# A change to a kernel

A Trainium2 kernel in raw Bass. Each change is traced through the code before it is run; then its result is given, and at the end why.

## The inputs

From the reference program:

~~~python
D_MODEL = 1024
BATCH = 1
SEQ = 256
DEPTH = 2
GRID_W = 64
CTX_LEN = 256
HEAD_DIM = 64
MIX_WIDTH = D_MODEL
RET_WIDTH = MIX_WIDTH // 4
SSD_WIDTH = MIX_WIDTH // 2
NA_WIDTH = MIX_WIDTH - RET_WIDTH - SSD_WIDTH
RET_HEADS = RET_WIDTH // HEAD_DIM
RET_DK = HEAD_DIM
SSD_HEADS = SSD_WIDTH // HEAD_DIM
SSD_HEADDIM = HEAD_DIM
SSD_GROUPS = 2
SSD_STATE = 64
SSD_CONV = 3
NA_HEADS = NA_WIDTH // HEAD_DIM
NA_WIN_ROWS = 8
NA_WIN_COLS = 16
NA_QBLOCK_COLS = 16
NA_KEY_COLS = NA_QBLOCK_COLS + NA_WIN_COLS
SCAN_CHUNK = 128
N_EXPERTS = 16
N_GROUPS = 4
EXPERTS_PER_GROUP = N_EXPERTS // N_GROUPS
TOP_K = 2
D_EXPERT = D_MODEL // 2
ROPE_BASE = 10000.0
EPS = 1e-6
IN_COLS = 4 * RET_WIDTH + 2 * SSD_WIDTH + 2 * SSD_GROUPS * SSD_STATE + 2 * SSD_HEADS + 3 * NA_WIDTH
SSD_XBC = SSD_WIDTH + 2 * SSD_GROUPS * SSD_STATE
SSD_XB = SSD_WIDTH + SSD_GROUPS * SSD_STATE
kernel_name = "hybrid_prefix_retention_ssd_natten_moe"
~~~

The reference program's inputs, by name, type and shape:

~~~text
x: float32 [1, 256, 1024]
c: float32 [1, 1024]
ctx: float32 [1, 256, 1024]
c_ctx: float32 [1024]
w_mod: float32 [2, 1024, 6144]
b_mod: float32 [2, 6144]
norm_mix: float32 [2, 1024]
norm_ffn: float32 [2, 1024]
w_in: float32 [2, 1024, 3088]
w_out: float32 [2, 1024, 1024]
ret_decay_f: float32 [2, 4]
ret_decay_b: float32 [2, 4]
ssd_conv_w: float32 [2, 3, 768]
ssd_conv_b: float32 [2, 768]
ssd_dt_bias_f: float32 [2, 8]
ssd_dt_bias_b: float32 [2, 8]
ssd_a_log_f: float32 [2, 8]
ssd_a_log_b: float32 [2, 8]
ssd_d: float32 [2, 8]
ssd_norm: float32 [2, 512]
na_q_norm: float32 [2, 64]
na_k_norm: float32 [2, 64]
na_rpb: float32 [2, 4, 15, 31]
router_w: float32 [1024, 16]
router_b: float32 [16]
w_gate: float32 [2, 16, 1024, 512]
w_up: float32 [2, 16, 1024, 512]
w_down: float32 [2, 16, 512, 1024]
~~~

## The kernel

This version passes the check below. Parts that the changes do not touch are left out, as marked.

~~~python
from contextlib import ExitStack
from dataclasses import dataclass
import math
import numpy as np
import concourse.bass as bass
from concourse import mybir
F32 = mybir.dt.float32
U32 = mybir.dt.uint32
I32 = mybir.dt.int32
ALU = mybir.AluOpType
ACT = mybir.ActivationFunctionType
AX = mybir.AxisListType
P = 128
D = 1024
KD = D // P
DEPTH = 2
GRID = 64
CTX = 256
SEQ = 256
TOK = CTX + SEQ
NT = TOK // P
HD = 64
RET_H, SSD_H, NA_H = 4, 8, 4
# ... lines 24 to 40 left out
C_ID, C_LE, C_GT, C_GE, C_LT, C_ONE, C_DRET = (P * i for i in range(7))
C_COS = 7 * P
C_SIN = C_COS + 128
C_TRI = C_SIN + 128
C_IOTA = C_TRI + 16
C_TOK = C_IOTA + P
C_FOLD = C_TOK + 4
N_CONST = C_FOLD + 32
L_BMOD, L_NMIX, L_NFFN, L_CW, L_CB = 0, 48, 56, 64, 82
N_COLP = 88
R_DTB, R_DEC, R_D, R_NQK, R_NORM = 0, 16, 40, 48, 560
N_ROWP = 1072
def shape_constants():
    c = np.zeros((P, N_CONST), np.float32)
    u = np.arange(P)[:, None]
    v = np.arange(P)[None, :]
    c[:, C_ID:C_ID + P] = u == v
    c[:, C_LE:C_LE + P] = u <= v
    c[:, C_GT:C_GT + P] = u > v
    c[:, C_GE:C_GE + P] = u >= v
    c[:, C_LT:C_LT + P] = u < v
    c[:, C_ONE:C_ONE + P] = 1.0
    c[:, C_DRET:C_DRET + P] = SCALE * (1.0 + (u == v))
    inv = (1.0 / (10000.0 ** (np.arange(16, dtype=np.float32) / 16))).astype(np.float32)
    for n in range(2):
        t = np.arange(P) + n * P
        for axis, pos in enumerate((t // GRID, t % GRID)):
            ang = pos[:, None].astype(np.float32) * inv
            for half in range(2):
                at = n * 64 + axis * 32 + half * 16
                c[:, C_COS + at:C_COS + at + 16] = np.cos(ang)
                c[:, C_SIN + at:C_SIN + at + 16] = np.sin(ang) * (1 if half else -1)
    i = np.arange(4)
    c[:, C_TRI:C_TRI + 16] = (i[None, :] < i[:, None]).reshape(1, 16)
    c[:, C_IOTA:C_IOTA + P] = v
    c[:, C_TOK:C_TOK + 4] = u + P * i[None, :] - NO_TOKEN
    c[:, C_FOLD:C_FOLD + 32] = u % 32 == np.arange(32)[None, :]
    return c
def trunk(nc, ins, out):
    x, ctx_in = ins["x"], ins["ctx"]
    es = ExitStack()
    with es:
        sems = {}
        def S(name):
            if name not in sems:
                sems[name] = es.enter_context(nc.semaphore(name))
            return sems[name]
        def per_layer(name, l):
            T = len(tiles(l))
            jobs = in_jobs(l)
            a, d = emptied(jobs, len(jobs))
            table = {
                "mod_pe": mod_units(l), "mod_row": mod_units(l), "in_pe": len(jobs), "in_act": a, "in_dve": d, "out_pe": N_OUT * T, "res_dve": N_OUT * T,
                "a_sq": NT, "a_hn": NT, "a_tr": KD, "a_evac": KD // 2, "a_evac_dve": KD // 2, "f_sq": T, "f_hn": T, "f_tr": KD, "f_evac": KD // 2, "f_evac_dve": KD // 2,
                "conv_dve": 6, "conv_act": 6, "x_tr": 5, "x_evac": 5, "ret_tr": NT, "ret_evac": NT, "rope": 2,
                "na_sq": NT, "na_ss": NT, "na_norm": NT, "naT_tr": NT, "naT_evac": NT,
                "rf_dve": T + 1, "rb_pool": T + 1, "seg_pe": T + 1, "e_act": T + 1,
                "vw_dve": 6, "st_pe": 6, "h_dve": 6, "mix_tr": KD, "mixT": KD,
                "diag0": len(segs(l)), "row0": len(segs(l)), "diag1": len(segs(l)), "row1": len(segs(l)),
                "ld_rowp": 16, "ld_bias": 16, "ld_nvw": 16, "nv_pe": NT, "nv_act": NT // 2,
            }
            table.update(dict.fromkeys(("sc_pe", "sl_dve", "mret_dve", "v_pool", "y_pe", "comb_dve", "dx_pool", "yz_dve",
                                        "yss_act", "gn_ms", "gn_rs", "na_out"), T))
            table.update(dict.fromkeys(("mf_dve", "mb_pool", "diag_pe"), 2 * T))
            table.update(dict.fromkeys(("s_pe", "mx_dve", "p_act", "pt_pe", "pt_dve", "pv_pe"), NA_H * T))
            table.update({"turn_pe": KD, "turn_act": KD, "f_stored": 16, "chosen_dve": 1, "pos_pe": 1, "rounds_dve": 1, "order_dve": 1})
            table.update(dict.fromkeys(("mod_turned", "mod_evac", "modA", "pad_zero", "na_ms", "na_rs",
                                        "dt_abs", "dt_ln", "nA_act", "loga", "cum_pe", "ex_act", "row0_pe",
                                        "row1_pe", "rt_pe", "rt_act", "rt_tr", "rt_sig"), 1))
            table.update(dict.fromkeys(("a_ms", "a_rs", "f_ms", "f_rs"), 2))
            return table[name]
        def upto(name, l, n):
            return n + sum(per_layer(name, m) for m in range(l))
        def sb(name, *shape):
            return es.enter_context(nc.sbuf_tensor(name, [P, *shape], F32))
        h = sb("h", NT, D)
        featT = sb("featT", KD, TOK)
        tokA = sb("tokA", NT, D)
        ring = sb("ring", 2, SLOT)
        const = sb("const", N_CONST)
        colp = sb("colp", DEPTH, N_COLP)
        condT = sb("condT", KD, 2)
        silT = sb("silT", KD, 32)
        mod = sb("mod", DEPTH, 48, 2)
        modA = sb("modA", DEPTH, 2, KD, 2)
        rw = sb("rw", KD + 1, NE)
        rb = sb("rb", NE)
        stat = sb("stat", 24)
        stat2 = sb("stat2", 24)
        pw = sb("pw", 64)
        zero8 = sb("zero8", KD)
        slot_i = es.enter_context(nc.sbuf_tensor("slot_i", [P, 2], U32))
        rounds = es.enter_context(nc.sbuf_tensor("rounds", [P, 2 * DEPTH], I32))
        order_i = es.enter_context(nc.sbuf_tensor("order_i", [P, NE], I32))
        ARENA = 30368
        arena = sb("arena", ARENA)
        cursor = [0]
        def carve(*shape):
            n = int(np.prod(shape))
            at = cursor[0]
            cursor[0] += n
            assert cursor[0] <= ARENA
            v = arena[:, at:at + n]
            if len(shape) == 2:
                v = v.rearrange("p (a b) -> p a b", a=shape[0])
            elif len(shape) == 3:
# ... lines 147 to 170 left out
        xpad = carve(6, 2, CTX + 2)
# ... lines 172 to 195 left out
        bias = carve(NA_H, 6, GRID)
# ... lines 197 to 211 left out
        rows = tokA.rearrange("p t d -> p (t d)")
        buffers = [slots[2], slots[3], ring[:, 1, :], slots[4], slots[5], ring[:, 0, :], featT.rearrange("p k c -> p (k c)"), rows]
# ... lines 214 to 255 left out
        ps = es.enter_context(nc.psum_tensor("ps", [P, 8, 512], F32))
        ident = const[:, C_ID:C_ID + P]
# ... lines 258 to 330 left out
        def mod_copy(l, u):
            if l > 0 and u < mods_in_scan(l):
                return tokA[:, u % 4, 768:768 + mod_width(l)]
            at = 512 * (u % 4)
            return featT.rearrange("p k c -> p (k c)")[:, at:at + mod_width(l)]
# ... lines 336 to 350 left out
        def static_pieces():
            p = []
            for l in range(DEPTH):
                if l == 0:
                    p += [("mod", *q) for q in STREAMS[0]]
                p += [("in", l, n) for n in range(N_IN)]
                p += [("mod", *q) for q in STREAMS[l + 1]]
# ... lines 358 to 367 left out
        def use_of(piece):
            kind, l, n = piece
            if kind == "mod":
# ... lines 371 to 463 left out
        def _(sp):
# ... lines 465 to 481 left out
            def layer_rows(l):
                rp = ins["rowp"]
                sp.dma_start(rowp, bass.AP(rp.tensor, l * N_ROWP, [[0, P], [1, N_ROWP]])).then_inc(S("ld_rowp"), 16)
                sp.dma_start(bias.rearrange("p a b c -> p (a b c)"), ins["bias"][l]).then_inc(S("ld_bias"), 16)
            for l in range(DEPTH):
                nt = len(tiles(l))
                mine = [q for q in static_pieces() if l == (max(stream_of(q) - 1, 0) if q[0] == "mod" else q[1])]
                if l > 0:
                    sp.wait_ge(S("up_pe"), (first + R) * NE)
                for m, piece in enumerate(mine):
# ... lines 492 to 500 left out
                    if piece == ("mod", *STREAMS[l + 1][3]):
# ... lines 502 to 553 left out
                        p = i * (N_TURN // 3) + n // 3
                        now, behind = expert_at(p), expert_at(p + (NE - 1))
                        load_behind(n, i * (N_TURN // 3), now)
                        load_behind(n + 1, i * (N_TURN // 3), now)
                        load_behind(n + 2, i * (N_TURN // 3), behind)
                last = expert_at(NE - 1)
                sp.wait_ge(S("gate_pe"), first * NE + more * NE + (NE - 1))
                load_expert(last, 2)
            sp.wait_ge(S("no_row"), 16 * DEPTH)
            for t in range(2):
                sp.wait_ge(S("h_end"), summed(DEPTH - 1, first, R, 1 - t))
                sp.dma_start(out[P * t:P * t + P, :], h[:, 2 + t, :]).then_inc(S("stored"), 16)
            sp.wait_ge(S("stored"), 32)
        @block.tensor
        def _(pe):
            mm = nc.tensor.matmul
            tr = nc.tensor.transpose
            pe.wait_ge(S("ld_const"), 16)
            def piece(q, w=512):
                return slots[slot_of(q)][:, 0:KD * w].rearrange("p (k c) -> p k c", k=KD)
            def turn_mod(l, u):
                w = mod_width(l)
                for f in range(w // P):
                    c = 2 * (u * w // P + f)
                    i = mm(mod_columns(l)[:, c:c + 2], mod_copy(l, u)[:, P * f:P * f + P],
                           const[:, C_FOLD:C_FOLD + 2], start=True, stop=True)
                return i
            def mod_unit(l, u):
                n, c = divmod(u * mod_width(l), 512)
                q = ("mod", *STREAMS[l][n])
                if c == 0:
                    pe.wait_ge(S(f"piece{slot_of(q)}"), landed(q))
                if u >= mod_lag(l):
                    pe.wait_ge(S("mod_row"), upto("mod_row", l, u - mod_lag(l) + 1))
                    turn_mod(l, u - mod_lag(l))
                for k in range(KD):
                    g = 32 * (k % 4)
                    i = mm(mod_row(l, u)[g:g + 32, :], silT[:, k, :], piece(q)[:, k, c:c + mod_width(l)],
                           start=k < 4, stop=k >= 4)
                i.then_inc(S("mod_pe"), 1)
            def mod_end(l):
                n = mod_units(l)
                pe.wait_ge(S("mod_row"), upto("mod_row", l, n))
                for u in range(n - mod_lag(l), n):
                    i = turn_mod(l, u)
                i.then_inc(S("mod_turned"), 1)
            def modulation(l):
                pe.wait_ge(S("sil"), 1)
                for u in range(mod_units(l)):
                    mod_unit(l, u)
# ... lines 604 to 609 stand in the diff
                    pe.wait_ge(S("row1"), upto("row1", l, len(segs(l))))
                for k in blocks:
                    if k >= 4:
                        name = which + ("_evac" if k % 2 == 0 else "_evac_dve")
                        pe.wait_ge(S(name), upto(name, l, (k - 4) // 2 + 1))
                    for j, t in enumerate(ts):
                        i = tr(ps[:, 1 + k % 4, P * t:P * t + P], tokA[:, t, P * k:P * k + P], ident)
# ... lines 617 to 624 stand in the diff
                        w = IN_PIECES[p][2]
                        W = piece(("in", l, p), w)
                    if n == 0 or jobs[n - 1][0] != name and kind != "fold":
                        pe.wait_ge(S(f"piece{slot_of(('in', l, p))}"), landed(("in", l, p)))
                    if n >= 4:
                        a, d = emptied(jobs, n - 3)
                        pe.wait_ge(S("in_act"), upto("in_act", l, a))
                        if d:
                            pe.wait_ge(S("in_dve"), upto("in_dve", l, d))
                    bank = ps[:, n % 4, :]
                    if kind == "f":
# ... lines 636 to 641 stand in the diff
                        for k in range(KD):
                            g = 32 * (k % 4)
                            o = mm(bank[g:g + 32, :], W[:, k, 240:272], featT[:, k, :], start=k < 4, stop=k >= 4)
                    elif kind == "fold":
                        pe.wait_ge(S("in_act"), upto("in_act", l, emptied(jobs, 3)[0]))
                        for t in range(NT):
                            o = mm(bank[:, 16 * t:16 * t + 16], dtT[:, P * t:P * t + P], FOLD16, start=True, stop=True)
                    else:
                        lo, hi = cols_needed(l, name, i)
                        for k in range(KD):
                            o = mm(bank[:, lo:hi], featT[:, k, P * i:P * i + P], W[:, k, lo:hi],
                                   start=k == 0, stop=k == KD - 1)
                    o.then_inc(S("in_pe"), 1)
                    if (name, i) == ("na_qk", 1):
                        turn_scan_operands(l)
                    if (name, i) == ("ret_vg", 1):
                        decay_sums(l)
                    if (name, i) == ("z", tiles(l)[len(tiles(l)) // 2 - 1]):
                        turn_na_operands(l)
            def turn_scan_operands(l):
                pe.wait_ge(S("in_dve"), upto("in_dve", l, dve_jobs_done(l, "ret_qk", NT - 1)))
                for n, f in enumerate((4, 0, 1, 2, 3)):
                    pe.wait_ge(S("conv_act"), upto("conv_act", l, {4: 1, 5: 2}.get(f, f + 3)))
                    if n >= 2:
                        pe.wait_ge(S("x_evac"), upto("x_evac", l, n - 1))
                    src = BCT[:, 0, :] if f == 4 else xT[:, f, :]
                    for t in range(NT):
                        i = tr(ps[:, 4 + n % 2, P * t:P * t + P], src[:, P * t:P * t + P], ident)
                    i.then_inc(S("x_tr"), 1)
                for t in range(NT):
                    full = t in tiles(l)
                    if t >= 2:
                        pe.wait_ge(S("rope"), upto("rope", l, t - 1))
                        pe.wait_ge(S("ret_evac"), upto("ret_evac", l, t - 1))
                    for b in range(0 if full else 2, 4):
                        i = tr(ps[:, 6 + t % 2, P * b:P * b + P], qk[:, t, P * b:P * b + P], ident)
                    i.then_inc(S("ret_tr"), 1)
            def turn_na_operands(l):
                jobs = in_jobs(l)
                pe.wait_ge(S("in_dve"), upto("in_dve", l, emptied(jobs, len(jobs))[1]))
                pe.wait_ge(S("ret_evac"), upto("ret_evac", l, NT))
                for t in range(NT):
                    full = t in tiles(l)
                    pe.wait_ge(S("na_norm"), upto("na_norm", l, t + 1))
                    if t >= 2:
                        pe.wait_ge(S("naT_evac"), upto("naT_evac", l, t - 1))
                    for b in range(0 if full else 2, 4):
                        i = tr(ps[:, 6 + t % 2, P * b:P * b + P], nqk[:, t, P * b:P * b + P], ident)
                    i.then_inc(S("naT_tr"), 1)
            def decay_sums(l):
# ... lines 692 to 717 left out
            def scan_tile(l, n, t):
# ... lines 719 to 731 left out
                c = slice(P * t, P * t + P)
                for g in range(2):
                    s = slice(64 * g, 64 * g + 64)
                    mm(ps[:, 6 + g, 0:P], BCT[s, 0, c], BCT[s, 1, c], start=True, stop=True)
                for r in range(RET_H):
                    s = slice(64 * (r % 2), 64 * (r % 2) + 64)
# ... lines 738 to 743 left out
                for d in dirs_of(t):
                    pe.wait_ge(S("h_dve"), upto("h_dve", l, 6))
                    for g in range(2):
                        s = slice(64 * g, 64 * g + 64)
# ... lines 748 to 750 left out
                    for r in range(RET_H):
                        s = slice(64 * (r % 2), 64 * (r % 2) + 64)
# ... lines 753 to 784 left out
            def na_values(l, ts):
                pe.wait_ge(S("ld_nvw"), upto("ld_nvw", l, 16))
                for t in ts:
                    for k in range(KD):
                        i = mm(ps[:, 6 + t // 2, 256 * (t % 2):256 * (t % 2) + 256], featT[:, k, P * t:P * t + P], nvw[:, k, :],
                               start=k == 0, stop=k == KD - 1)
                    i.then_inc(S("nv_pe"), 1)
            def attention(l):
                un = att_units(l)
                pe.wait_ge(S("comb_dve"), upto("comb_dve", l, len(tiles(l))))
                def scores(n):
                    t, hd = un[n]
                    s = slice(64 * (hd % 2), 64 * (hd % 2) + 64)
                    keys = TOK if t >= 2 else CTX
# ... lines 799 to 803 left out
                    if lat:
                        j = 2 - 2 * (t - 2)
                        pe.wait_ge(S("ld_bias"), upto("ld_bias", l, 16))
                        i = mm(ps[:, n % 2, CTX:TOK], ident, bias[:, hd, j:j + 4, :], start=False, stop=True)
                    i.then_inc(S("s_pe"), 1)
                def turn(n):
# ... lines 810 to 814 left out
                    for b in range(nk):
                        i = tr(ps[:, 2 + n % 2, P * b:P * b + P], Pm[:, n % 2, P * b:P * b + P], ident)
# ... lines 817 to 844 left out
            def output(l):
                ts = tiles(l)
                pe.wait_ge(S("na_out"), upto("na_out", l, len(ts)))
                for k in range(KD):
                    if k >= 2:
                        pe.wait_ge(S("mixT"), upto("mixT", l, k - 1))
                    for t in ts:
                        i = tr(ps[:, 6 + k % 2, P * t:P * t + P], tokA[:, t, P * k:P * k + P], ident)
# ... lines 853 to 860 left out
                for t in ts:
                    for half in range(N_OUT):
# ... lines 863 to 865 left out
                        for k in range(KD):
                            i = mm(ps[:, 4 + n % 2, :], featT[:, k, P * t:P * t + P], piece(p)[:, k, :],
# ... lines 868 to 870 left out
            def gate_rows(l, which):
                pe.wait_ge(S(f"diag{which}"), upto(f"diag{which}", l, len(segs(l))))
                if which == 1:
                    pe.wait_ge(S("row0"), upto("row0", l, len(segs(l))))
                for seg in segs(l):
                    for hf in range(2):
                        i = mm(ps[:, 2 * seg + hf, :], ONE, diag[:, seg, 512 * hf:512 * hf + 512],
                               start=True, stop=True)
                i.then_inc(S(f"row{which}_pe"), 1)
            def router(l):
                ts = tiles(l)
                pe.wait_ge(S("f_evac"), upto("f_evac", l, KD // 2))
                pe.wait_ge(S("f_evac_dve"), upto("f_evac_dve", l, KD // 2))
# ... lines 884 to 886 left out
                for k in range(KD):
                    g = 32 * (k % 4)
                    i = mm(ps[g:g + 32, 0, P * ts[0]:TOK], rw[:, k:k + 2, :], featT[:, k, P * ts[0]:TOK],
# ... lines 890 to 896 left out
            def turn_back(l):
                for k in range(KD):
# ... lines 899 to 902 left out
                    for t in tiles(l):
                        i = tr(ps[:, 4 + k % 4, P * t:P * t + P], featT[:, k, P * t:P * t + P], ident)
# ... lines 905 to 911 left out
            def experts(l):
# ... lines 913 to 922 left out
                def turn_x(r, u):
# ... lines 924 to 926 left out
                    for k in range(KD):
                        o = tr(ps[:, 5 + k // 4, P * (k % 4):P * (k % 4) + P], gathered[u % 2][:, P * k:P * k + P], ident)
# ... lines 929 to 955 left out
                def turn_h(r, q):
# ... lines 957 to 959 left out
                    for b in range(plan.columns(q) // P):
                        o = tr(ps[:, 2, P * b:P * b + P], hp[:, P * b:P * b + P], ident)
# ... lines 962 to 985 left out
                    o.then_inc(S("dn_pe"), 1)
                def turn_slots(r):
                    pe.wait_ge(S("row_steps"), r.all * 23 + (n_round * 4 + 26))
                    pe.wait_ge(S("who_dve"), r.heads + (len(units) + 1))
                    for j in range(2):
                        for i in range(T):
                            c = P * (T * j + i)
                            o = tr(ps[:, 7, c:c + P], slot_gate[:, j, i, :], ident)
                    o.then_inc(S("join_pe"), 1)
                def join(r, q):
                    j = plan.joined.index(q)
                    pe.wait_ge(S("slots_act"), n_round + 1)
                    pe.wait_ge(S("y_dve"), r.all * NE + (q + 1))
                    for i in range(T):
                        for half in range(2):
                            s = slice(64 * half, 64 * half + 64)
                            o = mm(joined_sum(i)[:, 512 * half:512 * half + 512], slot_rows[s, j, i, :],
                                   Yb[s, q % 2, 0:512], start=j == 0, stop=j == 1)
                        if j == 1:
                            o.then_inc(S("join_pe"), 1)
                pe.wait_ge(S("row1"), upto("row1", l, len(segs(l))))
                pe.wait_ge(S("turn_act"), upto("turn_act", l, KD))
                for u in range(2):
                    who(round_of(l, rounds_run[-1], 0), u)
                first, R = load_rounds(pe, l)
                rounds_run.append(R)
                with pe.Fori(0, R) as n_round:
                    r = round_of(l, first, n_round)
                    pe.wait_ge(S("round_dve"), r.all + (l + 1))
                    turn_x(r, 0)
                    for q in range(NE):
                        wide(r, q, 0)
                        if q > 0:
                            turn_h(r, q - 1)
                        wide(r, q, 1)
                        u = plan.unit_of(q)
                        if plan.opens(q) and u + 1 < len(units):
                            turn_x(r, u + 1)
                        if plan.opens(q):
                            if plan.joined and u + 1 == len(units):
                                pe.wait_ge(S("slots_act"), n_round + 1)
                            who(r, u + 2)
                        if q == NE - 1:
                            turn_h(r, q)
                        if q > 0:
                            down(r, q - 1)
                        if plan.joined and q == NE - 4:
                            turn_slots(r)
                    down(r, NE - 1)
                    for q in plan.joined:
# ... lines 1036 to 1042 stand in the diff
                attention(l)
                output(l)
                gate_rows(l, 1)
                norm_transpose(l, "f", tiles(l))
                router(l)
                turn_back(l)
                places(l)
                experts(l)
        @block.scalar
        def _(act):
            A = nc.scalar.activation
            chain = [0]
            def link(ins):
                chain[0] += 1
                ins.then_inc(S("act_chain"), 1)
                act.wait_ge(S("act_chain"), chain[0])
            rounds_run = {}
            act.wait_ge(S("ld_cond"), 16)
            act.wait_ge(S("zeroed"), 1)
            A(silT[:, :, 0:2], condT[:, :, :], ACT.Silu).then_inc(S("sil"), 1)
            def mod_rows(l, units):
                for u in units:
                    act.wait_ge(S("mod_pe"), upto("mod_pe", l, u + 1))
                    A(mod_copy(l, u), mod_row(l, u), ACT.Identity).then_inc(S("mod_row"), 1)
            def square_rows(l, which, ts):
                for t in ts:
                    if which == "a" and l > 0:
                        act.wait_ge(S("h_end"), summed(l - 1, *rounds_run[l - 1], NT - 1 - t))
                    elif which == "f":
                        act.wait_ge(S("res_dve"), upto("res_dve", l, N_OUT * (t - ts[0] + 1)))
                    A(tokA[:, t, :], h[:, t, :], ACT.Square, accum_out=stat[:, t:t + 1]).then_inc(S(which + "_sq"), 1)
# ... lines 1074 to 1079 stand in the diff
                        c = slice(CTX * seg, CTX * seg + CTX)
                        i = A(featT[:, k, c], ps[:, 1 + k % 4, c], ACT.Identity,
                              scale=modA[:, l, m, k, seg:seg + 1], bias=mod[:, l, 24 * m + k, seg:seg + 1])
                    i.then_inc(S(which + "_evac"), 1)
            def project(l):
                jobs = in_jobs(l)
                act.wait_ge(S("pad_zero"), upto("pad_zero", l, 1))
                for n, (name, kind, i, eng) in enumerate(jobs):
                    if eng != "A":
                        continue
                    if (name, i) == ("ret_vg", 0):
                        convolved(l)
                        softplus(l)
                        turn_scan_operands(l)
                        na_norm(l)
                    if (name, i) == ("z", tiles(l)[0]):
                        act.wait_ge(S("cum_pe"), upto("cum_pe", l, 1))
                        A(EX, ps[:, 4, 0:288], ACT.Exp).then_inc(S("ex_act"), 1)
                    act.wait_ge(S("in_pe"), upto("in_pe", l, n + 1))
                    bank = ps[:, n % 4, :]
                    if kind == "f":
                        if l < DEPTH - 1 or i != 5:
                            A(xpad[:, i, :, 1:CTX + 1], heads(bank, 2), ACT.Identity).then_inc(S("in_act"), 1)
                        else:
                            A(xpad[:, i, 1, 1:CTX + 1], bank[:, CTX:TOK], ACT.Identity).then_inc(S("in_act"), 1)
                    elif kind == "dt":
                        A(dtT, bank, ACT.Identity).then_inc(S("in_act"), 1)
                    elif name == "ret_vg":
                        o = A(ret(XV[:, i, :], HD).rearrange("p g (j c) -> p j g c", j=2),
                              bank[:, 0:256].rearrange("p (j g c) -> p j g c", j=2, g=2), ACT.Identity)
                        if i in tiles(l):
                            o = A(tokA[:, i, 0:256], bank[:, 256:512], ACT.Silu)
                        o.then_inc(S("in_act"), 1)
                    else:
                        A(tokA[:, i, 256:768], bank, ACT.Silu).then_inc(S("in_act"), 1)
                    if (name, i) == ("z", tiles(l)[len(tiles(l)) // 2 - 1]):
                        turn_na_operands(l)
            def convolved(l):
                for n, f in enumerate((4, 5, 0, 1, 2, 3)):
                    act.wait_ge(S("conv_dve"), upto("conv_dve", l, n + 1))
                    dst = xT[:, f, :] if f < 4 else BCT[:, f - 4, :]
                    if f == 5 and l == DEPTH - 1:
                        dst = dst[:, CTX:TOK]
                    A(dst, dst, ACT.Silu).then_inc(S("conv_act"), 1)
            def na_norm(l):
                for t in range(NT):
                    lo = 0 if t in tiles(l) else 256
                    act.wait_ge(S("in_dve"), upto("in_dve", l, dve_jobs_done(l, "na_qk", t)))
                    if t > 0:
                        act.wait_ge(S("na_ss"), upto("na_ss", l, t))
                    A(sq[:, lo:512], nqk[:, t, lo:512], ACT.Square).then_inc(S("na_sq"), 1)
            def turn_scan_operands(l):
                for n, f in enumerate((4, 0, 1, 2, 3)):
# ... lines 1133 to 1136 left out
                    A(dst, src, ACT.Identity).then_inc(S("x_evac"), 1)
                for t in range(NT):
                    lo = 0 if t in tiles(l) else 2
                    act.wait_ge(S("ret_tr"), upto("ret_tr", l, t + 1))
                    A(retT[:, lo:4, P * t:P * t + P], heads(ps[:, 6 + t % 2, :], 4)[:, lo:4, :],
                      ACT.Identity).then_inc(S("ret_evac"), 1)
            def turn_na_operands(l):
                for t in range(NT):
                    lo = 0 if t in tiles(l) else 2
                    act.wait_ge(S("naT_tr"), upto("naT_tr", l, t + 1))
                    A(naT[:, lo:4, P * t:P * t + P], heads(ps[:, 6 + t % 2, :], 4)[:, lo:4, :],
                      ACT.Identity).then_inc(S("naT_evac"), 1)
            def softplus(l):
# ... lines 1150 to 1152 left out
                link(A(dta[:, :, :], dta[:, :, :], ACT.Exp, scale=-1.0))
                A(dta[:, :, :], dta[:, :, :], ACT.Ln, bias=1.0).then_inc(S("dt_ln"), 1)
# ... lines 1155 to 1178 left out
            def na_values(l):
                for b in range(NT // 2):
                    act.wait_ge(S("nv_pe"), upto("nv_pe", l, 2 * b + 2))
                    A(nav[:, 2 * b:2 * b + 2, :], heads(ps[:, 6 + b, :], 2), ACT.Identity).then_inc(S("nv_act"), 1)
            def attention(l):
                for n, (t, hd) in enumerate(att_units(l)):
                    keys = TOK if t >= 2 else CTX
# ... lines 1186 to 1188 left out
                    A(Pm[:, n % 2, 0:keys], ps[:, n % 2, 0:keys], ACT.Exp, bias=nmx[:, n:n + 1],
                      accum_out=nsum[:, n:n + 1]).then_inc(S("p_act"), 1)
                    mod_rows(l + 1, mod_at(l + 1, "unit", n))
            def mixT(l):
                ts = tiles(l)
                lo, hi = P * ts[0], P * ts[-1] + P
                for k in range(KD):
                    act.wait_ge(S("mix_tr"), upto("mix_tr", l, k + 1))
                    A(featT[:, k, lo:hi], ps[:, 6 + k % 2, lo:hi], ACT.Identity).then_inc(S("mixT"), 1)
            def gate_rows(l, which):
                act.wait_ge(S(f"row{which}_pe"), upto(f"row{which}_pe", l, 1))
                for seg in segs(l):
                    A(grow[:, seg, :], flat(2 * seg, 1024), ACT.Identity).then_inc(S(f"row{which}"), 1)
            def affinities(l):
# ... lines 1203 to 1205 left out
                A(affT[:, P * ts[0]:TOK], ps[:, 0, P * ts[0]:TOK], ACT.Identity).then_inc(S("rt_act"), 1)
# ... lines 1207 to 1210 left out
            def turn_back(l):
                ts = tiles(l)
                act.wait_ge(S("f_tr"), upto("f_tr", l, KD))
                sigmoids(l)
                for k in range(KD):
                    act.wait_ge(S("turn_pe"), upto("turn_pe", l, k + 1))
                    A(tokA[:, ts[0]:NT, P * k:P * k + P], heads(ps[:, 4 + k % 4, :], NT)[:, ts[0]:NT, :],
                      ACT.Identity).then_inc(S("turn_act"), 1)
                act.wait_ge(S("turn_act"), upto("turn_act", l, KD))
                act.dma_start(rows_in[l].rearrange("(t p) d -> p t d", p=P), tokA[:, ts[0]:NT, :]
                              ).then_inc(S("f_stored"), 16)
            def experts(l):
# ... lines 1223 to 1228 left out
                def turned_x(r, u):
# ... lines 1230 to 1232 left out
                    A(XT[:, u % 2, :, :], heads(flat(5, 1024), KD), ACT.Identity).then_inc(S("xT_act"), 1)
# ... lines 1234 to 1239 left out
                def turned_h(r, q):
# ... lines 1241 to 1245 left out
                    A(H_[:, 0:n, :], heads(ps[:, 2, 0:P * n], n), ACT.Identity).then_inc(S("hT_act"), 1)
# ... lines 1247 to 1259 left out
                with act.Fori(0, R) as n_round:
# ... lines 1261 to 1263 left out
                    for q in range(NE):
# ... lines 1265 to 1274 left out
                        if plan.joined and q == NE - 4:
                            act.wait_ge(S("join_pe"), n_round * 3 + 1)
                            A(slot_rows.rearrange("p j t s -> p (j t s)"), ps[:, 7, :], ACT.Identity).then_inc(S("slots_act"), 1)
                    if not plan.joined:
                        store(r, NE - 1)
                    for i in range(0 if plan.joined else T):
                        t = t0 + i
                        act.wait_ge(S(f"back{2 * i % 4}"), backs(l, 2 * i, first, n_round))
                        A(tokA[:, t, :], back[2 * i % 4], ACT.Identity, scale=gate2[:, 1, t:t + 1]).then_inc(S("half_act"), 1)
# ... lines 1284 to 1295 left out
                gate_rows(l, 0)
                square_rows(l, "f", tiles(l))
                gate_rows(l, 1)
                norm_evac(l, "f", tiles(l))
                affinities(l)
                turn_back(l)
                experts(l)
        @block.vector
        def _(dve):
            V = nc.vector
            chain = [0]
            def link(ins):
                chain[0] += 1
                ins.then_inc(S("dve_chain"), 1)
                dve.wait_ge(S("dve_chain"), chain[0])
            def after(ins, name, l, n):
                ins.then_inc(S(name), 1)
                dve.wait_ge(S(name), upto(name, l, n))
            def modulation(l):
                dve.wait_ge(S("ld_colp"), 16 * DEPTH)
                dve.wait_ge(S("mod_turned"), upto("mod_turned", l, 1))
                parts = []
                for m in sorted({m for m, _ in STREAMS[l]}):
                    mine = [n for n, q in enumerate(STREAMS[l]) if q[0] == m]
                    b = 4 * STREAMS[l][mine[0]][1]
                    parts.append((m, b, b + 4 * len(mine), 4 * mine[0]))
                cols = heads(mod_columns(l), 48)
                for m, lo, hi, at in parts:
                    i = V.tensor_tensor(mod[:, m, lo:hi, :], cols[:, at:at + hi - lo, :],
                                        spread(colp[:, m, L_BMOD + lo:L_BMOD + hi], 2), ALU.add)
                after(i, "mod_evac", l, 1)
                for m, lo, hi, at in parts:
                    for which, c in ((0, L_NMIX), (1, L_NFFN)):
                        b = 24 * which + 8
                        if lo <= b < hi:
                            i = V.scalar_tensor_tensor(modA[:, m, which, :, :], mod[:, m, b:b + 8, :], 1.0,
                                                       spread(colp[:, m, c:c + 8], 2), ALU.add, ALU.mult)
                i.then_inc(S("modA"), 1)
            def norm_rows(l, which, ts):
                n = len(ts)
                for m, group in enumerate(norm_groups(ts)):
                    a = slice(group[0], group[-1] + 1)
                    dve.wait_ge(S(which + "_sq"), upto(which + "_sq", l, n if m else n - 1))
                    V.tensor_scalar(stat2[:, a], stat[:, a], 1.0 / D, EPS, ALU.mult, ALU.add
                                    ).then_inc(S(which + "_ms"), 1)
                for m, group in enumerate(norm_groups(ts)):
                    dve.wait_ge(S(which + "_rs"), upto(which + "_rs", l, m + 1))
                    for t in group:
                        V.tensor_scalar(tokA[:, t, :], h[:, t, :], stat2[:, t:t + 1], None, ALU.mult
                                        ).then_inc(S(which + "_hn"), 1)
# ... lines 1346 to 1351 stand in the diff
                        c = slice(CTX * seg, CTX * seg + CTX)
                        i = V.tensor_scalar(featT[:, k, c], ps[:, 1 + k % 4, c], modA[:, l, m, k, seg:seg + 1],
                                            mod[:, l, 24 * m + k, seg:seg + 1], ALU.mult, ALU.add)
                    i.then_inc(S(which + "_evac_dve"), 1)
            def project(l):
                jobs = in_jobs(l)
                for n, (name, kind, i, eng) in enumerate(jobs):
                    if eng != "D":
                        continue
                    dve.wait_ge(S("in_pe"), upto("in_pe", l, n + 1))
                    bank = ps[:, n % 4, :]
                    if kind == "fold":
                        dve.wait_ge(S("ld_rowp"), upto("ld_rowp", l, 16))
                        V.tensor_tensor(dtr.rearrange("p (t d) h -> p t (d h)", t=NT), heads(bank[:, 0:64], NT),
                                        repeat(rowp[:, R_DTB:R_DTB + 16], NT), ALU.add).then_inc(S("in_dve"), 1)
                        dve.wait_ge(S("in_dve"), upto("in_dve", l, 1))
                        V.scalar_tensor_tensor(dta[:, :, :], dtr[:, :, :], -1.0, dtr[:, :, :], ALU.mult, ALU.max
                                               ).then_inc(S("dt_abs"), 1)
                        convolve(l)
                        continue
                    lo, hi = cols_needed(l, name, i)
                    dst = {"ret_qk": qk, "na_qk": nqk}[name]
                    V.tensor_copy(dst[:, i, lo:hi], bank[:, lo:hi]).then_inc(S("in_dve"), 1)
                    if (name, i) == ("na_qk", NT - 1):
                        log_decays(l)
                        ret_triangle(l)
                        na_squares(l)
                        chunk_weights(l)
            def convolve(l):
                for n, f in enumerate((4, 5, 0, 1, 2, 3)):
                    dve.wait_ge(S("in_act"), upto("in_act", l, n + 1 + (n >= 2)))
                    full = l < DEPTH - 1 or f != 5
                    dst = heads(xT[:, f, :] if f < 4 else BCT[:, f - 4, :], 2)
                    sg = slice(0, 2) if full else slice(1, 2)
                    w = [colp[:, l, L_CW + 3 * f + j:L_CW + 3 * f + j + 1] for j in range(3)]
                    src = [xpad[:, f, sg, j:j + CTX] for j in range(3)]
                    link(V.tensor_scalar(dst[:, sg, :], src[0], w[0], colp[:, l, L_CB + f:L_CB + f + 1],
                                         ALU.mult, ALU.add))
                    link(V.scalar_tensor_tensor(dst[:, sg, :], src[1], w[1], dst[:, sg, :], ALU.mult, ALU.add))
                    V.scalar_tensor_tensor(dst[:, sg, :], src[2], w[2], dst[:, sg, :], ALU.mult, ALU.add
                                           ).then_inc(S("conv_dve"), 1)
            def na_squares(l):
                ts = tiles(l)
                for t in range(NT):
                    lo = 0 if t in ts else 4
                    dve.wait_ge(S("na_sq"), upto("na_sq", l, t + 1))
                    V.tensor_reduce(rs[:, t, lo:8], heads(sq, 8)[:, lo:8, :], AX.X, ALU.add
                                    ).then_inc(S("na_ss"), 1)
                dve.wait_ge(S("na_ss"), upto("na_ss", l, NT))
                V.tensor_scalar(rs[:, :, 4:8], rs[:, :, 4:8], 1.0 / HD, EPS, ALU.mult, ALU.add)
# ... lines 1402 to 1503 left out
            def scan_tail(l, n):
# ... lines 1505 to 1508 left out
                V.tensor_tensor(y2s, ys, heads(tokA[:, t, 256:768], 2), ALU.mult).then_inc(S("yz_dve"), 1)
# ... lines 1510 to 1521 left out
            def scan_gate(l, n):
# ... lines 1523 to 1528 left out
                V.scalar_tensor_tensor(heads(tokA[:, t, 256:768], 2), y2s, stat2[:, 20:21],
                                       heads(rowp[:, R_NORM:R_NORM + 512], 2), ALU.mult, ALU.mult)
                link(V.tensor_tensor(yr, yr, spread2(var, HD), ALU.mult))
                g = tokA[:, t, 0:256].rearrange("p (j g c) -> p g j c", j=2, g=2)
# ... lines 1533 to 1544 left out
            def attention(l):
                un = att_units(l)
                def maximum(n):
                    keys = TOK if un[n][0] >= 2 else CTX
# ... lines 1549 to 1558 left out
                def normalise(tile):
                    t = tiles(l)[tile]
                    c = slice(NA_H * tile, NA_H * tile + NA_H)
                    dve.wait_ge(S("pv_pe"), upto("pv_pe", l, NA_H * (tile + 1)))
                    link(V.reciprocal(nrec[:, c], nsum[:, c]))
                    o = V.tensor_tensor(heads(tokA[:, t, 768:1024], NA_H), heads(ps[:, 4 + 2 * (tile % 2), 0:256], NA_H),
# ... lines 1565 to 1575 left out
            def gate_diag(l, which):
                for seg in segs(l):
                    c = 24 * which + 16
                    V.tensor_tensor(heads(diag[:, seg, :], KD), repeat(ident, KD),
                                    spread(mod[:, l, c:c + 8, seg], P), ALU.mult).then_inc(S(f"diag{which}"), 1)
            def residual(l):
# ... lines 1582 to 1585 left out
                for t in ts:
                    for half in range(N_OUT):
                        c = slice(512 * half, 512 * half + 512)
# ... lines 1589 to 1709 left out
            def experts(l):
# ... lines 1711 to 1723 left out
                def result(r, q):
# ... lines 1725 to 1728 left out
                    if plan.joined:
                        bank = 4 if q == NE - 1 else 3
                        for half in range(2):
                            s = slice(64 * half, 64 * half + 64)
                            o = V.tensor_tensor(Yb[s, q % 2, 0:512], ps[s, bank, :], grow[s, 1, 512 * half:512 * half + 512], ALU.mult)
                        for g in range(4 if plan.middle(q) else 0):
                            s = slice(32 * g, 32 * g + 32)
# ... lines 1736 to 1804 left out
                def add_rows(n_round):
                    for i in range(T):
# ... lines 1807 to 1809 left out
                        V.scalar_tensor_tensor(tokA[:, t, :], back[q % 4], gate2[:, 0, t:t + 1], tokA[:, t, :], ALU.mult, ALU.add
                                               ).then_inc(S("both_dve"), 1)
                        dve.wait_ge(S("both_dve"), ended(l, first, n_round, i + 1))
                        V.tensor_tensor(tokA[:, t, :], tokA[:, t, :], grow[:, t // 2, :], ALU.mult).then_inc(S("gated_dve"), 1)
                        dve.wait_ge(S("gated_dve"), ended(l, first, n_round, i + 1))
                        V.tensor_tensor(h[:, t, :], h[:, t, :], tokA[:, t, :], ALU.add).then_inc(S("h_end"), 1)
# ... lines 1816 to 1872 left out
        def _(pool):
# ... lines 1874 to 1881 left out
            def rope(l):
                for n, t in enumerate((2, 3)):
# ... lines 1884 to 1890 left out
                    for half in range(2):
                        o, s = slice(16 * half, 16 * half + 16), slice(16 - 16 * half, 32 - 16 * half)
# ... lines 1893 to 1984 left out
            for l in range(DEPTH):
# ... lines 1986 to 1989 left out
                for c in (0, CTX + 1):
# ... lines 1991 to 2029 left out
def _layout(i):
# ... lines 2031 to 2041 left out
    a["bias"] = _bias(np.asarray(i["na_rpb"]))
# ... lines 2043 to 2071 left out
~~~

## The check

Each version is built for the chip and then run in the instruction-level simulator with its race detector on. The run must end, and the outputs must be finite and agree with the reference within bounds. A version can fail by a data race, a semaphore race, a deadlock, NaN or inf, wrong values, a read of memory that it has not written, or a refusal by the build. The simulator fills memory that was never written with NaN and refuses most reads of bytes that still belong to an earlier tile.

## Change 1, to the kernel above

~~~diff
--- before.py
+++ after.py
@@ -604,6 +604,14 @@
                     if u == 1:
                         norm_transpose(l, "a", range(NT), range(4))
                 mod_end(l)
+            def tiles_turned(l):
+                for t in range(NT):
+                    pe.wait_ge(S("a_hn"), upto("a_hn", l, t + 1))
+                    for k in range(KD):
+                        c = CTX * (k % 2) + P * (t % 2)
+                        i = tr(ps[:, 4 * (t // 2) + k // 2, c:c + P], tokA[:, t, P * k:P * k + P], ident)
+                        if t % 2 == 1 and k % 2 == 1:
+                            i.then_inc(S("a_tr"), 1)
             def norm_transpose(l, which, ts, blocks=range(KD)):
                 pe.wait_ge(S(which + "_hn"), upto(which + "_hn", l, len(ts)))
                 if which == "f":
@@ -617,8 +625,6 @@
                     i.then_inc(S(which + "_tr"), 1)
             def project(l):
                 jobs = in_jobs(l)
-                pe.wait_ge(S("a_evac"), upto("a_evac", l, KD // 2))
-                pe.wait_ge(S("a_evac_dve"), upto("a_evac_dve", l, KD // 2))
                 for n, (name, kind, i, _) in enumerate(jobs):
                     if kind != "fold":
                         p = [q[0] for q in IN_PIECES].index(name)
@@ -636,6 +642,10 @@
                         c = P * (i % 4)
                         lo = 0 if (l < DEPTH - 1 or i != 5) else CTX
                         for k in range(KD):
+                            if n == 0:
+                                of_act = (k if l == 0 else k // 2) % 2 == 0
+                                evac = "a_evac" if of_act else "a_evac_dve"
+                                pe.wait_ge(S(evac), upto(evac, l, k // 2 + 1 if l == 0 else 2 * (k // 4) + k % 2 + 1))
                             o = mm(bank[:, lo:TOK], W[:, k, c:c + P], featT[:, k, lo:TOK],
                                    start=k == 0, stop=k == KD - 1)
                     elif kind == "dt":
@@ -1036,7 +1046,10 @@
                         join(r, q)
             modulation(0)
             for l in range(DEPTH):
-                norm_transpose(l, "a", range(NT), range(4 if l == 0 else 0, KD))
+                if l == 0:
+                    norm_transpose(l, "a", range(NT), range(4, KD))
+                else:
+                    tiles_turned(l)
                 project(l)
                 scan(l)
                 na_values(l, range(NT - 1))
@@ -1074,6 +1087,16 @@
             def norm_evac(l, which, ts):
                 m = 0 if which == "a" else 1
                 act.wait_ge(S("modA"), upto("modA", l + m, 1))
+                if which == "a" and l > 0:
+                    for seg in range(2):
+                        for k in (0, 1, 4, 5):
+                            act.wait_ge(S("a_tr"), upto("a_tr", l, 4 * seg + k // 2 + 1))
+                            c = slice(CTX * seg, CTX * seg + CTX)
+                            i = A(featT[:, k, c], ps[:, 4 * seg + k // 2, CTX * (k % 2):CTX * (k % 2) + CTX], ACT.Identity,
+                                  scale=modA[:, l, m, k, seg:seg + 1], bias=mod[:, l, 24 * m + k, seg:seg + 1])
+                            if seg == 1:
+                                i.then_inc(S("a_evac"), 1)
+                    return
                 for k in range(0, KD, 2):
                     act.wait_ge(S(which + "_tr"), upto(which + "_tr", l, k + 1))
                     for seg in (segs(l) if which == 'f' else [0, 1]):
@@ -1346,6 +1369,16 @@
             def norm_evac(l, which):
                 m = 0 if which == "a" else 1
                 dve.wait_ge(S("modA"), upto("modA", l + m, 1))
+                if which == "a" and l > 0:
+                    for seg in range(2):
+                        for k in (2, 3, 6, 7):
+                            dve.wait_ge(S("a_tr"), upto("a_tr", l, 4 * seg + k // 2 + 1))
+                            c = slice(CTX * seg, CTX * seg + CTX)
+                            i = V.tensor_scalar(featT[:, k, c], ps[:, 4 * seg + k // 2, CTX * (k % 2):CTX * (k % 2) + CTX], modA[:, l, m, k, seg:seg + 1],
+                                                mod[:, l, 24 * m + k, seg:seg + 1], ALU.mult, ALU.add)
+                            if seg == 1:
+                                i.then_inc(S("a_evac_dve"), 1)
+                    return
                 for k in range(1, KD, 2):
                     dve.wait_ge(S(which + "_tr"), upto(which + "_tr", l, k + 1))
                     for seg in (segs(l) if which == "f" else [0, 1]):
~~~

### Trace

1. The diff, hunk by hunk.
 - PE: new `tiles_turned(l)`. It waits on `a_hn` per tile, transposes `tokA` into all eight banks of `ps`, and increments `a_tr`.
 - PE `project`: the two full waits on `a_evac` and `a_evac_dve` are removed.
 - PE `project`, kind "f": for `n == 0`, a wait per `k` on one of the same two semaphores.
 - PE layer loop: layer 0 keeps `norm_transpose(..., range(4, KD))`; layer 1 calls `tiles_turned`.
 - ACT `norm_evac`: a branch for "a" with `l > 0`, over seg 0,1 and k 0,1,4,5, writing `featT`, incrementing `a_evac` at seg 1.
 - DVE `norm_evac`: the mirror for k 2,3,6,7 and `a_evac_dve`.

2. Placement in PSUM. The address is bank `4 * (t // 2) + k // 2`, column `c = CTX * (k % 2) + P * (t % 2)`. For t=0,k=0: bank 0, columns 0:128. For t=1,k=1: bank 0, 384:512. For t=2,k=5: bank 6, 256:384. For t=3,k=7: bank 7, 384:512. The four blocks of a bank (two k, two t) fill exactly 512 fp32, and 64 transposes fill eight banks with no overlap. The readers take bank `4 * seg + k // 2`, columns `CTX * (k % 2)` for 256, and write `featT[:, k, CTX*seg : +CTX]`. Tiles 2·seg and 2·seg+1 land in token order, so the mapping agrees.

3. Count of `a_tr`. It rises only where t and k are both odd: four times at t=1, four times at t=3, so 8, which equals `"a_tr": KD`. Readers wait for `4 * seg + k // 2 + 1`: k=0 or 1, seg 0 needs 1; k=5, seg 0 needs 3; k=7, seg 1 needs 8. The n-th increment comes at t=1,k=2n-1, after both k of bank n-1 for both tiles. The Trainium skill's TensorE page states that matmuls start and complete in program order, so the increment covers all four blocks. Does a reader share a bank with a PE write? A bank is read only after its last transpose, and seg 1 goes to banks 4 to 7 while seg 0 is read from 0 to 3. No.

4. Count of the evacuations. ACT at seg 1 increments at k=0,1,4,5 (1 to 4); DVE at k=2,3,6,7 (1 to 4). Both equal `KD // 2`, so `upto` stays right. The PE waits with `2 * (k // 4) + k % 2 + 1`: k=0 → `a_evac` 1, k=1 → 2, k=2 → `a_evac_dve` 1, k=3 → 2, k=4 → `a_evac` 3, k=5 → 4, k=6 → `a_evac_dve` 3, k=7 → 4. Each names the right engine and instruction. In layer 0, even k → `a_evac` at k//2+1 and odd k → `a_evac_dve` at k//2+1, matching the old loops `range(0, KD, 2)` and `range(1, KD, 2)`. The counts hold in both layers.

5. Does the first projection overwrite an unread bank? Job 0 writes bank 0 with `start` at k=0. In layer 1 bank 0 holds k=0,1 of seg 0, read by ACT. The wait `a_evac` 1 is raised by ACT's seg 1, k=0, which follows all four seg 0 instructions; ScalarE is a strict FIFO per the skill's TensorE page. So bank 0 is drained. Bank 1 belongs to DVE and is first written by job 1, after job 0's k=7 has taken both semaphores to 4. Banks 2 and 3 follow. In layer 0 the turned blocks lie in banks 1 to 4, and job 0 touches only bank 0.

6. Is job 0 really of kind "f"? If not, the removed waits would have no successor. The definition of `in_jobs` is left out. `convolve` waits on `in_act` for `n + 1 + (n >= 2)` over f = 4,5,0,..., so ACT's first two emptied jobs are the f jobs 4 and 5 and the third is dt. DVE's first `in_dve` is the fold, which waits for three ACT jobs. Job 0 is therefore f. Later jobs sit behind k=7 on the same queue, so they inherit the removed ordering.

7. Banks 0, 5, 6 and 7 were not written by the old layer 1 turn. Could layer 0 still be reading them? Readers of PSUM are ACT and DVE. On ACT, `square_rows(l, "a", ...)` for layer 1 comes after `experts(0)`, and DVE's first `a_hn` needs `a_sq` at 3 and `a_rs`. On DVE, `add_rows` waits on `both_dve` and `gated_dve` for each tile before going on to `norm_rows`. Thus earlier reads on either engine precede the first `a_hn`. The `mod_columns` reads of stream 1 end before `modA` 2, which layer 0's "f" evacuation already needed, and stream 2 belongs to layer 1's scan and attention. The bodies of `who` and `places` are left out, but their readers can only be these two engines.

8. Can `featT` or `tokA` be overwritten early, now that seg 0 is evacuated before tile 3 is normalised? `featT` doubles as a weight buffer. Any evacuation needs `a_hn` 2, which follows `h_end` of tiles 0 to 2, and in DVE order it follows every `add_rows` step of tile 3 as well; those need every gathered row, hence every expert finished. The buffer loads by SP are left out and unchanged. For `tokA`, DVE writes tile t and then raises `a_hn` to t+1, which the PE waits for before reading t. ACT writes `tokA` again only in `ret_vg` or `z`, after an `in_pe` that follows all transposes.

9. Layer 0 with the finer waits: `featT` there also holds `mod_copy`. ACT's evacuation waits `modA`, which follows `mod_turned`, so PE's turns are over; the first matmul reads `featT[:, 0]` after `a_evac` 1. Both segs of that k are written by then, since the increment sits on the second.

10. Operands. The DVE instruction has one PSUM tensor input and two pointer scalars in SBUF, fp32 throughout; ACT has the same form. Transposes are 128 × 128 fp32 into one bank each. A transpose may set or clear written-bits, but job 0 and each later group start with `start=True` on their own bank, so nothing accumulates onto the turned data. All legal.

11. Could the engines wait in a ring? PE waits only on `a_hn` in `tiles_turned`; `a_hn` needs `a_sq` and `a_rs`, none of which needs `a_tr`. ACT and DVE then need `a_tr`, which PE raises without waiting for an evacuation. Job 0 needs the weight piece and the evacuations, neither of which needs job 0. No cycle.

12. Weighing. No fault was found. The riskiest new access is job 0's write to bank 0 in layer 1 while the seg 1 evacuation is under way; it is closed by `pe.wait_ge(S(evac), ...)` at k=0 with `a_evac` raised only at `seg == 1`. What remains open is left-out code that might use partial `a_tr` or `a_evac` values. The forecast is a pass.

Verdict before the run: it passes the check (chance of passing: 88 in 100).

### Result

The version passed the check. It also gave the right result on a Trainium2 chip.

## Why change 1 passed

A near version failed with a data race:

~~~text
PsumBankConflict: PSUM bank conflict (core 0): Activation READ(ps) and the earlier PE WRITE(ps) both use PSUM bank 0, partitions 0-31, and nothing orders them: the earlier instruction is PE instruction #2180 and engine Activation is only synchronized with PE instructions through #2164.
Prior Instruction I-4309 :  PE Matmult wait:S[a_hn]>=8 out=[dt.float32@ps_set+384:[[4096, 128], [1, 128]]] in=[dt.float32@const_set:[[1332, 128], [1, 128]], dt.float32@tokA_set+3072:[[4096, 128], [1, 128]]] start_tensor_calc=True stop_tensor_calc=True is_transpose=True tile_size=(128, 128) tile_position=(0, 0)  update:S[a_tr]++1
[cut]
~~~

From that version to this one (the hunks that bear on the fault; 2 others are left out):

~~~diff
--- before.py
+++ after.py
@@ -609,6 +609,7 @@
                     pe.wait_ge(S("a_hn"), upto("a_hn", l, t + 1))
                     for k in range(KD):
-                        i = tr(ps[:, k, P * t:P * t + P], tokA[:, t, P * k:P * k + P], ident)
-                        if t % 2 == 1:
+                        c = CTX * (k % 2) + P * (t % 2)
+                        i = tr(ps[:, 4 * (t // 2) + k // 2, c:c + P], tokA[:, t, P * k:P * k + P], ident)
+                        if t % 2 == 1 and k % 2 == 1:
                             i.then_inc(S("a_tr"), 1)
             def norm_transpose(l, which, ts, blocks=range(KD)):
@@ -1088,8 +1090,8 @@
                 if which == "a" and l > 0:
                     for seg in range(2):
-                        for k in range(0, KD, 2):
-                            act.wait_ge(S("a_tr"), upto("a_tr", l, KD * seg + k + 1))
+                        for k in (0, 1, 4, 5):
+                            act.wait_ge(S("a_tr"), upto("a_tr", l, 4 * seg + k // 2 + 1))
                             c = slice(CTX * seg, CTX * seg + CTX)
-                            i = A(featT[:, k, c], ps[:, k, c], ACT.Identity,
+                            i = A(featT[:, k, c], ps[:, 4 * seg + k // 2, CTX * (k % 2):CTX * (k % 2) + CTX], ACT.Identity,
                                   scale=modA[:, l, m, k, seg:seg + 1], bias=mod[:, l, 24 * m + k, seg:seg + 1])
                             if seg == 1:
@@ -1370,8 +1372,8 @@
                 if which == "a" and l > 0:
                     for seg in range(2):
-                        for k in range(1, KD, 2):
-                            dve.wait_ge(S("a_tr"), upto("a_tr", l, KD * seg + k + 1))
+                        for k in (2, 3, 6, 7):
+                            dve.wait_ge(S("a_tr"), upto("a_tr", l, 4 * seg + k // 2 + 1))
                             c = slice(CTX * seg, CTX * seg + CTX)
-                            i = V.tensor_scalar(featT[:, k, c], ps[:, k, c], modA[:, l, m, k, seg:seg + 1],
+                            i = V.tensor_scalar(featT[:, k, c], ps[:, 4 * seg + k // 2, CTX * (k % 2):CTX * (k % 2) + CTX], modA[:, l, m, k, seg:seg + 1],
                                                 mod[:, l, 24 * m + k, seg:seg + 1], ALU.mult, ALU.add)
                             if seg == 1:
~~~

The easiest place to break was the overlap itself: segment 0 is evacuated while the PE is still turning tiles 2 and 3. The near version wrote `ps[:, k, P * t:P * t + P]`, so bank k held all four tiles of block k. ACT's segment 0 read of bank 0 waited for `a_tr` 1 in that layer, given after tile 1, and nothing ordered it with tile 3's write to the same bank.

The message shows this pair. The PE write has output offset 384, which is P * 3, and waits for `a_hn` >= 8, which is 4 + 4, so tile 3 of layer 1. ACT was ordered only through #2164, sixteen instructions before #2180, which is likely tile 1's block 0.

Different columns do not help: the Trainium skill's PSUM page states that two engines on one bank and 32-partition quadrant collide even at disjoint columns. That rule, applied by the message, decides the case.

Here `ps[:, 4 * (t // 2) + k // 2, c:c + P]` puts tiles 0 and 1 in banks 0 to 3 and tiles 2 and 3 in banks 4 to 7. `if t % 2 == 1 and k % 2 == 1` signals a bank only after its four blocks, and each bank has one evacuating engine. A reader waiting for `4 * seg + k // 2 + 1` therefore finds its bank finished.

The trace in hindsight. The forecast was right. Steps 2 and 3 decided it; step 3 asked the near version's question and closed it. Step 12 ranked job 0's write as riskier.

False:
- Step 2, "64 transposes": 4 tiles times 8 blocks is 32.
- Step 3, "the n-th increment comes at t=1,k=2n-1": true for 1 to 4; 5 to 8 come at t=3, k=2(n-4)-1.
- Step 7, "needs `a_sq` at 3": `norm_rows` runs both groups' waits first, so 4.
- Step 8, "tiles 0 to 2": hence 0 to 3. "ACT writes `tokA` again only in `ret_vg` or `z`": `turn_back` writes it too, later.

Steps 6, 7 and 8 leaned on left-out code (`in_jobs`, layer order, SP loads). The simulator and chip runs showed no fault there.

To carry over. When an evacuation is moved to start while TensorE is still writing, check that each bank is completely written before its first reader is released, or that the later writes to it are ordered after that read, since disjoint columns of one bank and quadrant still collide.
